# A change to a kernel

A Trainium2 kernel in Tile for eight cores. Each change is traced through the code before it is run; then its result is given, and at the end why.

## The inputs

From the reference program:

~~~python
D_MODEL = 1024
BATCH = 1
SEQ = 512
DEPTH = 2
D_FF = 2816
EPS = 1e-6
FOURIER_GROUPS = 8
FOURIER_GROUP_DIM = 128
FOURIER_WIDTH = FOURIER_GROUPS * FOURIER_GROUP_DIM
DIL_PAIRS = ((128, 1), (512, 4), (2048, 16))
DIL_HEADS_PER_GROUP = 2
DIL_HEAD_DIM = 64
DIL_HEADS = DIL_HEADS_PER_GROUP * len(DIL_PAIRS)
DIL_WIDTH = DIL_HEADS * DIL_HEAD_DIM
DIL_OUT_WIDTH = DIL_HEADS_PER_GROUP * DIL_HEAD_DIM
DIFF_HEADS = 4
DIFF_HEAD_DIM = 64
DIFF_QK_WIDTH = DIFF_HEADS * 2 * DIFF_HEAD_DIM
DIFF_V_DIM = 2 * DIFF_HEAD_DIM
DIFF_V_WIDTH = DIFF_HEADS * DIFF_V_DIM
SUBLN_EPS = 1e-5
Q_BLOCK = 128
IN_WIDTH = FOURIER_WIDTH + 3 * DIL_WIDTH + 2 * DIFF_QK_WIDTH + DIFF_V_WIDTH
N_BRANCHES = 3
NUM_BUCKETS = 32
MAX_DISTANCE = 1024
N_BIAS_HEADS = DIL_HEADS + DIFF_HEADS
NEG_INF = -1e30
kernel_name = "hybrid_gated_fourier_dilated_diff_encoder"
_drawn_inputs = setup_float32
def setup_float32(seed: int = 0) -> dict:
    key = jax.random.key(0)
    ks = jax.random.split(key, 26)
    def nrm(k, shape, fan_in):
        return jax.random.normal(k, shape, jnp.float32) * (fan_in ** -0.5)
    def gain(k, shape):
        return 1.0 + 0.05 * jax.random.normal(k, shape, jnp.float32)
    L = DEPTH
    return {
        "x": jax.random.normal(ks[0], (BATCH, SEQ, D_MODEL), jnp.float32),
        "g_ffn1": gain(ks[1], (L, D_MODEL)),
        "w_ffn1_gate": nrm(ks[2], (L, D_MODEL, D_FF), D_MODEL),
        "w_ffn1_up": nrm(ks[3], (L, D_MODEL, D_FF), D_MODEL),
        "w_ffn1_down": nrm(ks[4], (L, D_FF, D_MODEL), D_FF),
        "g_mix": gain(ks[5], (L, D_MODEL)),
        "w_in": nrm(ks[6], (L, D_MODEL, IN_WIDTH), D_MODEL),
        "w_gate": nrm(ks[7], (L, D_MODEL, N_BRANCHES * D_MODEL), D_MODEL),
        "b_gate": 0.02 * jax.random.normal(ks[8], (L, N_BRANCHES * D_MODEL), jnp.float32),
        "w_br_a": nrm(ks[9], (L, FOURIER_WIDTH, D_MODEL), FOURIER_WIDTH),
        "w_br_b": nrm(ks[10], (L, DIL_OUT_WIDTH, D_MODEL), DIL_OUT_WIDTH),
        "w_br_c": nrm(ks[11], (L, DIFF_V_WIDTH, D_MODEL), DIFF_V_WIDTH),
        "w_out": nrm(ks[12], (L, D_MODEL, D_MODEL), D_MODEL),
        "lam_q1": 0.1 * jax.random.normal(ks[13], (L, DIFF_HEAD_DIM), jnp.float32),
        "lam_k1": 0.1 * jax.random.normal(ks[14], (L, DIFF_HEAD_DIM), jnp.float32),
        "lam_q2": 0.1 * jax.random.normal(ks[15], (L, DIFF_HEAD_DIM), jnp.float32),
        "lam_k2": 0.1 * jax.random.normal(ks[16], (L, DIFF_HEAD_DIM), jnp.float32),
        "subln_g": gain(ks[17], (L, DIFF_V_DIM)),
        "rel_bias": 0.5 * jax.random.normal(ks[18], (NUM_BUCKETS, N_BIAS_HEADS), jnp.float32),
        "g_ffn2": gain(ks[19], (L, D_MODEL)),
        "w_ffn2_gate": nrm(ks[20], (L, D_MODEL, D_FF), D_MODEL),
        "w_ffn2_up": nrm(ks[21], (L, D_MODEL, D_FF), D_MODEL),
        "w_ffn2_down": nrm(ks[22], (L, D_FF, D_MODEL), D_FF),
        "g_final": gain(ks[23], (D_MODEL,)),
    }
def setup_float32(seed=0):
    import zlib
    import numpy as np
    out = dict(_drawn_inputs(seed))
    spreads = {}
    factors = {'b_gate': 8.0, 'lam_q1': 3.32, 'lam_k1': 2.879, 'lam_q2': 3.246, 'lam_k2': 3.84}
    for name, (base, spread) in spreads.items():
        noise = np.random.default_rng([zlib.crc32(name.encode()), seed]).standard_normal(out[name].shape)
        drawn = base * np.exp(spread * noise) if base else spread * noise
        out[name] = __import__('jax').numpy.asarray(drawn.astype(out[name].dtype))
    for name, factor in factors.items():
        out[name] = (out[name] * factor).astype(out[name].dtype)
    return out
def setup_inputs():
    return {k: jnp.asarray(v).astype(jnp.bfloat16) for k, v in setup_float32(0).items()}
~~~

## The kernel

This version passes the check below. Parts that the changes do not touch are left out, as marked.

~~~python
import math
import numpy as np
import ml_dtypes
import concourse.bass as bass
from concourse import mybir
BF = mybir.dt.bfloat16
F32 = mybir.dt.float32
ACT = mybir.ActivationFunctionType
ALU = mybir.AluOpType
AX = mybir.AxisListType
GROUPS = [list(range(8))]
ALLC = ("core_a", "core_b", "hbm")
S, D, DFF, L = 512, 1024, 2816, 2
FL = DFF // 8
NH = 2
TW = 32
NEG = -1e30
LEAD = 2.0
WARM = {(1, 1, 0): 12, (4, 1, 0): 12, (5, 1, 0): 4, (5, 1, 16): 6}
SPLIT = {"1": (1, 1), "2": (0, 1), "4": (1, 1), "5": (0, 1)}
WARM0 = 20
FFN_PRIO = {"silu": (8,), "ffn": (4, 1, 9, 0), "yp": (9,), "order": (3, 3, 1, 0), "start": (8, 7, 3, 6, 1)}
ORDERS = [
# ... lines 24 to 28 left out
PRIO = [
# ... lines 30 to 41 left out
def input_shard_spec():
    return {
        "w_ffn1_gate": (None, None, ALLC),
        "w_ffn1_up": (None, None, ALLC),
        "w_ffn1_down": (None, ALLC, None),
        "w_ffn2_gate": (None, None, ALLC),
        "w_ffn2_up": (None, None, ALLC),
        "w_ffn2_down": (None, ALLC, None),
        "w_out": (None, ALLC, None),
    }
class Sched:
    LAT = {"PE": 0.2, "ACT": 0.2, "DVE": 0.14, "POOL": 0.0, "DMA": 0.7, "LD": 2.0, "ST": 1.0}
    def __init__(self):
        self.free = {e: 0.0 for e in self.LAT}
        self.tasks, self.ev, self.n = [], {}, 0
        self.slots = {"g": [0.0] * 8}
        self.cur = None
        self.t = 0.0
    def spawn(self, gen, prio, at=0.0):
        t = {"k": (prio, self.n), "gen": gen, "ready": at, "pend": at, "op": None, "ev": None, "same": None}
        self.n += 1
        self.tasks.append(t)
        self.advance(t)
    def rel(self, pool):
        t = self.cur
        self.slots[pool].append(max(t["ready"], t["pend"]))
    def advance(self, t):
        while True:
# ... lines 70 to 72 left out
            except StopIteration:
                self.tasks.remove(t)
                return
            if r[0] == "ev":
                if r[1] not in self.ev:
                    t["ev"], t["op"] = r[1], None
                    return
                t["ready"] = max(t["ready"], self.ev[r[1]])
            elif r[0] in ("set", "post"):
                self.ev[r[1]] = max(t["ready"], t["pend"])
                if r[0] == "set":
                    t["ready"] = self.ev[r[1]]
                    t["same"] = None
                for o in list(self.tasks):
                    if o["ev"] == r[1]:
                        o["ev"] = None
                        o["ready"] = max(o["ready"], self.ev[r[1]])
                        self.advance(o)
                self.cur = t
# ... lines 92 to 96 left out
            else:
                t["op"] = r
                return
    def start(self, t):
        e = t["op"][0]
        ready = t["ready"]
        if e == "PE" and t["same"] == "PE":
            ready -= self.LAT["PE"]
        s = max(ready, self.free["DMA" if e == "LD" else e])
        for f in t["op"][2:]:
            if f in self.slots:
                if not self.slots[f]:
                    return None
                s = max(s, min(self.slots[f]))
        return s
    def run(self):
        while self.tasks:
            best, key = None, None
            for t in self.tasks:
                if t["op"] is None:
                    continue
                s = self.start(t)
                if s is not None and (key is None or (round(s, 2), t["k"]) < key):
                    best, key = t, (round(s, 2), t["k"])
            t, s = best, self.start(best)
            e, dur, flags = t["op"][0], t["op"][1], t["op"][2:]
            for f in flags:
                if f in self.slots:
                    self.slots[f].remove(min(self.slots[f]))
            self.t = s
            self.free["DMA" if e == "LD" else e] = s + dur
            done = s + dur + self.LAT[e]
            t["pend"] = max(t["pend"], done)
            if "nw" in flags:
                t["same"] = None
                t["ready"] = max(t["ready"], s)
            else:
                t["ready"], t["same"] = done, e
            t["op"] = None
            self.advance(t)
def PE(cols, *flags):
    return ("PE", cols / 1950.0, *flags)
def A(n, *flags):
    return ("ACT", 0.06 + n * 0.00084, *flags)
def V(n, *flags):
    return ("DVE", 0.07 + n * 0.00103, *flags)
def EV(*name):
    return ("ev", name)
def SET(*name):
    return ("set", name)
def POST(*name):
    return ("post", name)
def _bucket(rel):
    rel = np.asarray(rel)
    half, max_exact = 16, 8
    ret = np.where(rel > 0, half, 0)
    n = np.abs(rel)
    nf = np.maximum(n, 1).astype(np.float32)
    large = max_exact + (
        np.log(nf / np.float32(max_exact)) / np.float32(math.log(1024 / max_exact)) * np.float32(half - max_exact)
    ).astype(np.int32)
    large = np.minimum(large, half - 1)
    return ret + np.where(n < max_exact, n, large)
def _consts():
    b16 = ml_dtypes.bfloat16
# ... lines 162 to 165 left out
    g = np.arange(128)
    ang = 2 * np.pi * ((g[:, None] * g[None, :]) % 128) / 128
    cg = np.concatenate([np.cos(ang), np.sin(ang)], 1) / 16
    s = np.arange(512)
    ang = 2 * np.pi * ((s[:, None] * s[None, :257]) % 512) / 512
    cs = np.stack([np.cos(ang), -np.sin(ang)], 0) / 16
    cs[1, :, 256] = 0.0
    cs = cs.reshape(2, 4, 128, 257).transpose(2, 0, 1, 3).reshape(128, 2056)
    def seg(dist, valid, n):
        oh = np.zeros((33, n), np.float32)
        bk = _bucket(dist)
        for j in range(len(dist)):
            if valid[j]:
                oh[bk[j], j] = 1.0
            else:
                oh[32, j] = NEG
        return oh
    d = np.arange(1024) - 511
    oh_d = seg(d, np.ones(1024, bool), 1024)
# ... lines 185 to 189 left out
    oh = np.concatenate([oh_d, oh_0, oh_1, oh_2], 1)
    return eye.astype(b16), cg.astype(b16), cs.astype(b16), oh.astype(b16)
def kernel(tc, ins, outs):
    nc = tc.nc
# ... lines 194 to 204 left out
    sc = Sched()
    issued = []
    sends = []
    def exchange(dst, src, stream, **pattern):
        with tc.collective(replica_groups=GROUPS, shared_outs=[dst], sems=1, stream=stream) as c:
            inc = c.remote_dma_broadcast_einops(dst, src, remote_sem=c.sems[0], **pattern)
            if sends:
                tc.add_manual_dep(
                    c.last_trigger.ins, sends[-1].ins.name,
                    mybir.DependencyInfo(mybir.DependencyClass.NoSync, mybir.DependencyReason.DATA),
                    reason="order of sends",
                )
            sends.append(c.last_trigger)
            c.wait_inc(c.sems[0], inc, acquire=[dst])
    def mm(out, lhsT, rhs, start, stop):
        issued.append((sc.t, nc.tensor.matmul(out, lhsT=lhsT, rhs=rhs, start=start, stop=stop)))
    def tr(out, in_, idn):
        issued.append((sc.t, nc.tensor.transpose(out, in_, idn)))
    with ExitStack() as es:
        cp = es.enter_context(tc.sbuf_pool(name="const", bufs=1))
        wp = es.enter_context(tc.sbuf_pool(name="wts", bufs=1))
        ap = es.enter_context(tc.sbuf_pool(name="act", bufs=1))
        xp = es.enter_context(tc.sbuf_pool(name="xch", bufs=1))
        dp = es.enter_context(tc.tile_pool(name="dram", bufs=1, space=bass.MemoryType.DRAM))
        ps = es.enter_context(tc.psum_pool(name="ps", bufs=8))
        def ct(name, shape, dt=BF):
            return cp.tile(shape, dt, name=name)
        def gps(shape=(128, 512), dt=F32):
            return ps.tile(list(shape), dt, name="g")
        dps = tps = gps
        xt = ap.tile([128, 4, 1024], BF, name="xt", tag="ux")
# ... lines 236 to 271 left out
        W = {}
        chain, paced = [], [False]
        def wdma(out, in_):
            d = sp.dma_start(out=out, in_=in_)
            chain.append(d)
            if not paced[0]:
                if len(chain) > 8:
                    tc.add_manual_dep(
# ... lines 280 to 282 left out
                    )
                return
            while len(issued) > 1 and issued[1][0] < sc.t - LEAD:
                issued.pop(0)
            if issued and issued[0][0] < sc.t - LEAD:
                tc.add_manual_dep(
# ... lines 289 to 292 left out
        def piece(nbytes, run, out, in_):
            slow = 1.0 if paced[0] or len(chain) < 8 else 1.3
            yield ("LD", nbytes * slow / (360e3 if run >= 512 else 180e3), "nw")
            wdma(out, in_)
        def load_ffn(l, i):
            wg = wp.tile([128, 8, FL], BF, name="wg", bufs=2)
            wu = wp.tile([128, 8, FL], BF, name="wu", bufs=2)
            wd = wp.tile([128, 3, 1024], BF, name="wd", bufs=2)
            W["ffn", l, i] = (wg, wu, wd)
            n = 2 if (l, i) != (0, 1) else 4
            for c in range(0, 8, n):
                for t, nm in ((wg, "gate"), (wu, "up")):
                    src = ins[f"w_ffn{i}_{nm}"][l].rearrange("(c p) n -> p c n", p=128)
                    yield from piece(128 * n * FL * 2, 704, t[:, c:c + n], src[:, c:c + n])
            yield POST("wgu", l, i)
            if (l, i) == (0, 1):
# ... lines 309 to 312 left out
            for c in range(2):
                yield from piece(256e3, 2048, wd[:, c, :], src[c * 128:(c + 1) * 128])
            yield from piece(192e3, 2048, wd[0:96, 2, :], src[256:352])
            yield POST("wd", l, i)
        def load_tables():
            for h in range(NH):
                yield from piece(140e3, 2048, xrow[h * 32:(h + 1) * 32, :], x_in[0, bass.ds(pid * 32 + h * 256, 32), :])
            yield POST("xrow")
            par = pid % 2
            cls = pid % 4
            yield from piece(140e3, 2048, oh[:, 0:OH0], oh_d[:, bass.ds((1 - par) * 128, 896)])
            yield from piece(140e3, 2048, oh[:, OH0:OH1], oh_d[:, bass.ds((3 - cls) + 1024, 1024)])
            yield from piece(140e3, 2048, oh[:, OH1:OHE], oh_d[:, 2052:2564])
            yield POST("tab")
        def load_mix(l):
            wi = ins["w_in"][l]
            def cols(dst, off, n):
                step = 4 if n == 128 else 8
                for c in range(0, 8, step):
                    yield from piece(
                        step * n * 256, n * 2, dst[:, c:c + step],
                        wi[c * 128:(c + step) * 128, bass.ds(off, n)].rearrange("(c p) n -> p c n", p=128),
                    )
# ... lines 336 to 339 left out
            wk = w["k"] = wp.tile([128, 8, 128], BF, name="wk")
            yield from cols(wk[:], hd * 128 + C4, 128)
            wq = w["q"] = wp.tile([128, 8, 128], BF, name="wq")
            yield from cols(wq[:], hd * 128 + C3, 128)
            yield POST("wkq", l)
            wv = w["v"] = wp.tile([128, 8, 128], BF, name="wv")
            yield from cols(wv[:], hd * 128 + C5, 128)
            yield POST("wv", l)
            wb = w["b"] = wp.tile([128, 8, 576], BF, name="wb")
# ... lines 349 to 352 left out
            wf = w["f"] = wp.tile([128, 8, 128], BF, name="wf")
            yield from cols(wf[:], pid * 128, 128)
            yield POST("wf", l)
            wgt = w["g"] = wp.tile([128, 3, 8, 128], BF, name="wgt")
# ... lines 357 to 372 left out
            wa = w["a"] = wp.tile([128, 8, 128], BF, name="wa")
# ... lines 374 to 378 left out
            wbb = w["bb"] = wp.tile([64, 2, 128], BF, name="wbb")
            yield from piece(32e3, 256, wbb[:], ins["w_br_b"][l][:, bass.ds(pid * 128, 128)].rearrange("(c p) n -> p c n", p=64))
            wc = w["c"] = wp.tile([128, 4, 128], BF, name="wc")
            yield from piece(128e3, 256, wc[:], ins["w_br_c"][l][:, bass.ds(pid * 128, 128)].rearrange("(c p) n -> p c n", p=128))
            wo = w["o"] = wp.tile([128, 1, 1024], BF, name="wo")
            yield from piece(256e3, 2048, wo[:, 0, :], ins["w_out"][l])
            yield POST("wo", l)
        def loader():
            yield from load_ffn(0, 1)
            yield from load_tables()
            yield from load_mix(0)
            paced[0] = True
            yield from load_ffn(0, 2)
            yield EV("ffndone", 0)
            yield from load_ffn(1, 1)
            yield EV("mixdone", 0)
            yield from load_mix(1)
            yield EV("ffndone", 2)
            yield from load_ffn(1, 2)
        gT = ct("gT", [128, 64], F32)
        bgh = ct("bgh", [128, 6], F32)
        u_all = xp.tile([128, NH, 8, 8, TW], BF, name="u")
        xo = {}
        def rsqrt(dst, src, scale, eps, shape, nm):
            yield ("ACT", 2 * (0.15 + shape[1] * 0.00084) + 0.1)
            v = ap.tile(shape, F32, name=nm + "v")
            nc.scalar.activation(out=v[:], in_=src, func=ACT.Ln, scale=scale, bias=epsc[eps][0:shape[0]])
            nc.scalar.activation(out=dst, in_=v[:], func=ACT.Exp, scale=-0.5)
        def sigmoid(e, n):
            yield ("DVE", 0.2)
            nc.vector.tensor_scalar_min(out=e, in0=e, scalar1=1e16)
            yield A(n)
            nc.scalar.activation(out=e, in_=e, func=ACT.Ln, bias=1.0)
            yield A(n)
            nc.scalar.activation(out=e, in_=e, func=ACT.Exp, scale=-1.0)
        def start_gains():
            yield PE(64, "g")
            p = gps([128, 16], BF)
            tr(p[:], gfirst[:], eye[0:16, 0:16])
            yield V(16)
            nc.vector.tensor_copy(out=gT[:, 0:16], in_=p[:])
            sc.rel("g")
            yield SET("gT")
        def more_gains():
            yield PE(64, "g")
            p = gps([128, 48], BF)
            tr(p[:], grow[:], eye[0:48, 0:48])
            yield V(48)
            nc.vector.tensor_copy(out=gT[:, 16:64], in_=p[:])
            sc.rel("g")
            yield V(6)
            nc.vector.tensor_scalar(out=bgh[:], in0=gT[:, 58:64], scalar1=-1.0, scalar2=None, op0=ALU.mult)
        def first_norm(h):
            if h == 1:
                yield EV("x1")
            ss = ap.tile([128, 2], F32, name=f"fss{h}")
            j0 = ap.tile([128, 1024], BF, name=f"junk{h}", tag="tg0" if h == 0 else "tg2")
            j1 = ap.tile([128, 1024], BF, name=f"junkb{h}", tag="tg1" if h == 0 else "rc0s")
# ... lines 437 to 440 left out
            nc.vector.tensor_tensor_reduce(
                out=j1[:], in0=xs[:, 1], in1=xs[:, 1], scale=1.0, scalar=0.0, op0=ALU.mult, op1=ALU.add, accum_out=ss[:, 1:2]
            )
            yield ("join",)
            r = ap.tile([128, 2], F32, name=f"fr{h}")
            yield from rsqrt(r[:], ss[:], 1.0 / D, 1e-6, [128, 2], f"fs{h}")
            for b in range(2):
                yield ("DVE", 0.4, "nw") if b == 0 else ("DVE", 0.4)
                nc.vector.tensor_scalar(out=xs[:, b], in0=xs[:, b], scalar1=r[:, b:b + 1], scalar2=None, op0=ALU.mult)
            yield EV("gT")
            for c2 in range(4):
# ... lines 452 to 457 left out
                def evac(pt, c2):
                    for c in range(2):
                        cc = c2 * 2 + c
                        src = pt[:, c].rearrange("p b (r w) -> p (b r) w", w=TW)
                        if c2 % 2 == 0:
                            yield A(256, "nw")
                            nc.scalar.activation(out=u_all[:, h, :, cc, :], in_=src, func=ACT.Copy, scale=gT[:, cc:cc + 1])
                        else:
                            yield V(256, "nw")
                            nc.vector.tensor_scalar(out=u_all[:, h, :, cc, :], in0=src, scalar1=gT[:, cc:cc + 1], scalar2=None, op0=ALU.mult)
                    sc.rel("g")
                    yield SET("fe", h, c2)
                yield ("spawn", evac(pt, c2), 1)
            for c2 in range(4):
                yield EV("fe", h, c2)
            yield SET("u", 0, h, 0)
        def own_x():
            yield EV("xrow")
            yield PE(512, "g")
            xps = tps([128, 8, 64], BF)
            for c in range(8):
                tr(xps[:, c, :], xrow[:, c * 128:(c + 1) * 128], eye[0:64, 0:64])
            for h in range(NH):
                yield V(256, "nw")
                xo[-1, h] = ap.tile([128, 8, TW], F32, name=f"xo{h}", bufs=2)
                nc.vector.tensor_copy(out=xo[-1, h][:], in_=xps[:, :, h * TW:(h + 1) * TW])
            sc.rel("g")
            yield SET("own")
        GROW = [0, 16, 32, 8, 24, 40, 48]
        def u_part(h, w0, wn):
            return u_all[:, h].rearrange("p r c w -> p (r c w)")[:, 64 * w0:64 * (w0 + wn)].rearrange("p (r c w) -> p r c w", r=8, c=8)
        def parts(stage, h):
            return ((0, TW // 2), (TW // 2, TW // 2)) if SPLIT.get(str(stage), (0, 0))[h] else ((0, TW),)
        def backs(h, kt, wd, scale, stage):
            yp = ap.tile([128, 64 * TW], BF, name=f"yp{h}")
            rc = xp.tile([128, 64 * TW], BF, name=f"rc{h}")
            for w0, wn in parts(stage, h):
                part = [t[:, 64 * w0:64 * (w0 + wn)].rearrange("p (s c w) -> p s c w", s=8, c=8) for t in (yp, rc)]
                yield ("spawn", back(h, kt, wd, scale, stage, w0, wn, *part), 0)
        def back(h, kt, wd, scale, stage, w0, wn, yp, rc):
            part = "" if wn == TW else f"w{w0}"
            ws = slice(w0, w0 + wn)
            n = len(kt)
            def evac(c, k, pd, on_dve):
                dst = yp[:, :, c:c + k, :].rearrange("p s c w -> p c s w")
                if on_dve:
                    yield V(8 * wn * k)
                    nc.vector.tensor_copy(out=dst, in_=pd[:])
                else:
                    yield A(8 * wn * k)
                    nc.scalar.copy(out=dst, in_=pd[:])
                sc.rel("g")
                yield SET("yp", stage, h, w0, c)
            chunks = ((0, 2, 0), (2, 2, 0), (4, 2, 0), (6, 1, 0), (7, 1, 1)) if wn == TW else ((0, 2, 0), (2, 2, 1), (4, 2, 0), (6, 2, 1))
            for c, k, on_dve in chunks:
                yield PE(8 * wn * n * k, "g")
                pd = gps([128, k, 8, wn])
                for ci in range(k):
                    for j, (ht, rows) in enumerate(kt):
                        mm(
                            pd[:, ci], wd[0:rows, j, (c + ci) * 128:(c + ci + 1) * 128],
                            ht.rearrange("p (s w) -> p s w", w=TW)[:, :, ws], j == 0, j == n - 1,
                        )
                yield ("spawn", evac(c, k, pd, on_dve), FFN_PRIO["yp"][0])
            for c, _, _ in chunks:
                yield EV("yp", stage, h, w0, c)
            yield ("POOL", 0.6)
            exchange(
                rc.rearrange("p s c w -> p s (c w)"), yp.rearrange("p s c w -> p s (c w)"), f"s{h}{part}",
                rearrange="R p S f -> S p R f",
            )
            warm = WARM.get((stage, h, w0), 0)
            if warm:
                yield PE(0, "g", "nw")
                sm = tps([128, 8, wn])
                yield ("spawn", keep_warm(sm[:].rearrange("p c w -> p (c w)"), warm, "warm", stage, h, w0), 9)
            yield ("DMA", 1.46 * wn / TW)
            yield SET("a2a", stage, h, w0)
            if warm:
                yield EV("warm", stage, h, w0)
                yield PE(64 * wn)
            else:
                yield PE(64 * wn, "g")
                sm = tps([128, 8, wn])
            for r in range(8):
                mm(sm[:], ident, rc[:, r], r == 0 and not warm, r == 7)
            yield EV("own")
            yield V(8 * wn)
            if (stage, h) not in xo:
                xo[stage, h] = ap.tile([128, 8, TW], F32, name=f"xo{h}", bufs=2)
            xn = xo[stage, h][:, :, ws]
            nc.vector.scalar_tensor_tensor(
                out=xn, in0=sm[:], scalar=scale, in1=xo[stage - 1, h][:, :, ws], op0=ALU.mult, op1=ALU.add
            )
            sc.rel("g")
            g0 = GROW[stage + 1]
            xg = ap.tile([128, 8, wn], F32, name=f"xg{h}{part}")
            yield V(8 * wn, "nw")
            nc.vector.tensor_tensor(
                out=xg[:], in0=xn, in1=gT[:, g0:g0 + 8].unsqueeze(2).broadcast_to([128, 8, wn]), op=ALU.mult
            )
            yield A(8 * wn)
            sq = ap.tile([128, 8, wn], BF, name=f"sq{h}{part}")
# ... lines 561 to 565 left out
            r = ap.tile([128, wn], F32, name=f"r{h}{part}")
            yield from rsqrt(r[:], ss[:], 1.0 / D, 1e-6, [128, wn], f"rs{h}{part}")
            sc.rel("g")
            yield V(8 * wn)
            if stage < 5:
                xb = ap.tile([128, 8, wn], BF, name=f"xn{h}{part}")
                nc.vector.tensor_tensor(
                    out=xb[:], in0=xg[:], in1=r[:].unsqueeze(1).broadcast_to([128, 8, wn]), op=ALU.mult
                )
                yield ("POOL", 0.6)
                exchange(
                    u_part(h, w0, wn).rearrange("p r c w -> p r (c w)"), xb[:].rearrange("p c w -> p (c w)"), f"s{h}{part}",
                    repeat="R p f -> S p R f",
                )
                yield ("DMA", 1.46 * wn / TW)
                yield SET("u", stage + 1, h, w0)
                return
            xb = ap.tile([128, 2, wn, 4], BF, name=f"xl{h}{part}")
            nc.vector.tensor_tensor(
                out=xb[:].rearrange("p q w j -> p j q w"), in0=xg[:].rearrange("p (j q) w -> p j q w", q=2),
                in1=r[:].unsqueeze(1).unsqueeze(1).broadcast_to([128, 4, 2, wn]), op=ALU.mult,
            )
            m = 4 * wn
# ... lines 589 to 593 left out
            fin = ap.tile([m, 256], BF, name=f"fin{h}{part}")
# ... lines 595 to 597 left out
            rf = xp.tile([m, 8, 256], BF, name=f"rf{h}{part}", tag={0: "rA0", TW // 2: "rA1"}.get(h * (w0 + TW // 2), "rf"))
            exchange(rf[:], fin[:], f"s{h}{part}", repeat="R p f -> S p R f")
            yield ("DMA", 1.46 * wn / TW)
            yield ("ST", 0.4)
            nc.sync.dma_start(
                out=out[0, h * 256:(h + 1) * 256].rearrange("(r p) (j d) -> (p j) r d", p=TW, j=4)[4 * w0:4 * (w0 + wn)],
                in_=rf[:],
            )
            yield ("DMA", 1.46 * wn / TW)
        def ffn(l, i, stage):
            if stage == 0:
# ... lines 609 to 612 left out
            for h in range(NH):
                for w0, _ in parts(stage - 1, h):
                    yield EV("u", stage, h, w0)
                yield EV("wgu", l, i)
                wg, wu, wd = W["ffn", l, i]
                hT = ap.tile([128, 3, 256], BF, name=f"hT{h}")
                def silu(f, m, pg, pu):
                    yield A(256)
                    th = ap.tile([128, 256], F32, name="th", bufs=3)
                    nc.scalar.activation(out=th[0:m], in_=pg[0:m], func=ACT.Exp, scale=-1.0)
                    yield from sigmoid(th[0:m], 256)
                    yield V(256)
                    sl = ap.tile([128, 256], F32, name="sl", bufs=3)
                    nc.vector.tensor_tensor(out=sl[0:m], in0=th[0:m], in1=pg[0:m], op=ALU.mult)
                    sc.rel("g")
                    yield EV("up", stage, h, f)
                    yield V(256)
                    nc.vector.tensor_tensor(out=hT[0:m, f], in0=sl[0:m], in1=pu[f][0:m], op=ALU.mult)
                    sc.rel("g")
                    yield SET("hT", stage, h, f)
                pu = {}
                def moving(c):
                    if len(parts(stage - 1, h)) == 1:
                        return u_all[:, h, :, c, :]
                    two = u_all[:, h].rearrange("p r c w -> p (r c w)").rearrange("p (q r c w) -> p q r c w", q=2, r=8, c=8)
                    return two[:, :, :, c, :].rearrange("p q r w -> p r q w")
                for f, up in ORDERS[FFN_PRIO["order"][2 * l + i - 1]]:
                    m = min(128, FL - f * 128)
                    first = stage == 0 and h == 0 and f == 0 and not up
                    if first:
                        yield PE(2048)
                        p = first_p
                    else:
                        yield PE(2048, "g")
                        p = gps([128, 256])
                    for c in range(8):
                        mm(p[0:m], (wu if up else wg)[:, c, f * 128:f * 128 + m], moving(c), c == 0 and not first, c == 7)
                    if up:
                        pu[f] = p
                        yield SET("up", stage, h, f)
                    else:
                        yield ("spawn", silu(f, m, p, pu), FFN_PRIO["silu"][0])
                kt = [(hT[0:min(128, FL - f * 128), f], min(128, FL - f * 128)) for f in range(3)]
                for f in range(3):
                    yield EV("hT", stage, h, f)
                yield EV("wd", l, i)
                if h == 1:
                    yield SET("ffndone", stage)
                yield ("spawn", backs(h, kt, wd, 0.5, stage), 0)
        def keep_warm(p, n, *event):
            for j in range(n):
                yield PE(256, "nw")
                mm(p, idle[:, 0:128], idle[:, 0:p.shape[-1]], j == 0, False)
            yield SET(*event)
        HD = ct("HD", [128, 2, 512])
        HB = ct("HB", [128, 768])
        lamb = ct("lamb", [128, 2], F32)
        def tables():
            yield EV("tab")
            wrow = ap.tile([1, OHE], BF, name="wrow")
            for a, e, j in ((0, 512, 0), (512, OH0, 0), (OH0, 1408, 1), (1408, OH1, 1), (OH1, OH2, 2), (OH2, OHE, 3)):
                yield PE(e - a, "g")
                pw = gps([1, e - a])
                mm(pw[:], rb[:, j:j + 1], oh[:, a:e], True, True)
                yield A(e - a)
                nc.scalar.copy(out=wrow[:, a:e], in_=pw[:])
                sc.rel("g")
            yield ("LD", 0.05)
            scr = dp.tile([1, OHE], BF, name="scr")
            nc.sync.dma_start(out=scr[:], in_=wrow[:])
            base = scr[:]
            def hankel(off, step, n):
                return bass.AP(tensor=base.tensor, offset=base.offset + off, ap=[[step, 128], [1, n]])
            yield V(256)
            lf = ct("lf", [1, 2, 128], F32)
            for j in range(2):
                nc.vector.tensor_tensor(out=lf[:, j, :], in0=lamr[:, 2 * j, :], in1=lamr[:, 2 * j + 1, :], op=ALU.mult)
            yield V(256)
            ls = ct("ls", [1, 2, 2], F32)
            nc.vector.tensor_reduce(out=ls[:], in_=lf[:].rearrange("p a (l n) -> p a l n", l=2), axis=AX.X, op=ALU.add)
            yield A(4)
            le = ct("le", [1, 2, 2], F32)
# ... lines 695 to 699 left out
            for l in range(2):
                nc.vector.tensor_scalar(
                    out=lm[:, l:l + 1], in0=lm[:, l:l + 1], scalar1=-(0.8 - 0.6 * math.exp(-0.3 * l)), scalar2=None, op0=ALU.add
                )
            onef = ct("onef", [1, 128], F32)
# ... lines 705 to 713 left out
            for t, n in ((HD[:, 0], 512), (HD[:, 1], 512), (HB[:, 0:512], 512), (HB[:, 512:768], 256)):
                yield PE(n, "g")
                p = gps([128, n])
                mm(p[:], rev, t, True, True)
                yield A(n)
                nc.scalar.activation(out=t, in_=p[:], func=ACT.Copy, scale=-1.0)
                sc.rel("g")
            yield PE(64, "g")
            pl = tps([128, 2])
            mm(pl[:], onef[:], lm[:], True, True)
            yield V(2)
            nc.vector.tensor_copy(out=lamb[:], in_=pl[:])
            sc.rel("g")
            yield SET("tables")
        def add_bias(lg, nb, low):
            nc.vector.tensor_tensor_reduce(
                out=lg[:], in0=lg[:], in1=nb, scale=1.0, scalar=3e38, op0=ALU.add, op1=ALU.min, accum_out=low
            )
        def mixer(l, stage):
            yield EV("u", stage, 0, 0)
            ux = ap.tile([128, 8, 512], BF, name="ux", tag="ux")
            uc = ap.tile([128, 8, 128], BF, name="uc")
            kT = ap.tile([128, 512], BF, name="kT")
            qT = ap.tile([128, 2, 128], BF, name="qT")
            k0 = ap.tile([128, 512], BF, name="k0")
            vB = ap.tile([128, 6, 64], BF, name="vB")
            vD = ap.tile([128, 4, 128], BF, name="vD")
            fT = ap.tile([128, 512], BF, name="fT")
            Bm = ap.tile([128, 4, 256], BF, name="Bm")
            tg = [ap.tile([128, 512], F32, name=f"tg{b}") for b in range(3)]
            mT = ap.tile([128, 512], BF, name="mT")
            rA = [xp.tile([128, 8, 256], BF, name=f"rA{h}") for h in range(NH)]
            rB = xp.tile([64, 8, 128], BF, name="rB")
            rC = [xp.tile([128, 8, 128], BF, name=f"rC{h}") for h in range(NH)]
            vcls = vpid % 4
            w = W["mix", l]
            def proj(wt, h, m=128):
                p = dps([128, 256])
                for c in range(8):
                    mm(p[0:m], wt[:, c], u_all[:, h, :, c, :], c == 0, c == 7)
                return p
            def spread(h):
                yield EV("u", stage, h, 0)
                yield V(512)
                nc.vector.tensor_copy(
                    out=uc[:, :, h * 64:(h + 1) * 64].rearrange("p c (r w) -> p c r w", r=8),
                    in_=u_all[:, h].rearrange("p r c (w k) -> p c r w k", k=4)[:, :, :, :, bass.ds(vcls, 1)]
                    .rearrange("p c r w k -> p c r (w k)"),
                )
                yield SET("uc", l, h)
                for q in range(2):
                    yield V(512)
                    o = h * 256 + q * 128
                    nc.vector.tensor_copy(
                        out=ux[:, :, o:o + 128].rearrange("p c (r w) -> p c r w", r=4),
                        in_=u_all[:, h, 4 * q:4 * q + 4].rearrange("p r c w -> p c r w"),
                    )
                    yield SET("ux", l, 2 * h + q)
            def kq(h):
# ... lines 773 to 776 left out
                def ek(p):
                    yield A(256)
                    nc.scalar.copy(out=kT[:, h * 256:(h + 1) * 256], in_=p[:])
                    sc.rel("g")
                    yield SET("kT", l, h)
# ... lines 782 to 786 left out
                yield A(128)
                nc.scalar.activation(out=qT[:, h], in_=p[:], func=ACT.Copy, scale=-0.125)
                sc.rel("g")
                yield SET("qT", l, h)
            def vals(h):
                yield EV("wv", l)
                for j in range(2 * h, 2 * h + 2):
# ... lines 794 to 796 left out
                    for c in range(8):
                        mm(pv[:], ux[:, c, j * 128:(j + 1) * 128], w["v"][:, c, :], c == 0, c == 7)
                    def ev(j, pv):
                        yield V(128)
                        nc.vector.tensor_copy(out=vD[:, j, :], in_=pv[:])
                        sc.rel("g")
                        yield SET("v", l, j)
                    yield ("spawn", ev(j, pv), PRIO[l]["vals"][h])
            def four_in(h):
                yield EV("u", stage, h, 0)
                yield EV("wf", l)
                yield PE(2048, "g")
                p = proj(w["f"], h)
                yield A(256)
                nc.scalar.copy(out=fT[:, h * 256:(h + 1) * 256], in_=p[:])
                sc.rel("g")
                yield SET("fT", l, h)
# ... lines 814 to 831 left out
            def gates(h):
                yield EV("u", stage, h, 0)
                for b in range(3):
# ... lines 835 to 837 left out
                    def eg(b, p):
                        yield A(256)
                        nc.scalar.activation(
                            out=tg[b][:, h * 256:(h + 1) * 256], in_=p[:], func=ACT.Exp, scale=-1.0,
                            bias=bgh[:, 3 * l + b:3 * l + b + 1],
                        )
                        sc.rel("g")
                        yield from sigmoid(tg[b][:, h * 256:(h + 1) * 256], 256)
                        yield SET("tg", l, h, b)
                    yield ("spawn", eg(b, p), 5)
            def diff(jq):
# ... lines 849 to 856 left out
                dg = ap.tile([128, 2, 128], BF, name="dg", bufs=2)
                Ps = [ap.tile([128, 512], BF, name=f"P{m}", bufs=2) for m in range(2)]
                def soft(m, lg):
                    yield V(512)
                    mx = ap.tile([128, 1], F32, name=f"mx{m}", bufs=2)
                    add_bias(lg, HD[:, jq], mx[:])
                    yield A(720)
                    sm = ap.tile([128, 1], F32, name=f"sm{m}", bufs=2)
                    nc.scalar.activation(out=Ps[m][:], in_=lg[:], func=ACT.Exp, scale=-1.0, bias=mx[:], accum_out=sm[:])
                    sc.rel("g")
                    yield V(1)
                    rc = ap.tile([128, 1], F32, name=f"rcp{m}", bufs=2)
                    nc.vector.reciprocal(out=rc[:], in_=sm[:])
                    yield V(128)
                    if m == 0:
                        nc.vector.tensor_scalar(out=dg[:, 0], in0=ident, scalar1=rc[:], scalar2=None, op0=ALU.mult)
                    else:
                        nc.vector.tensor_scalar(
                            out=dg[:, 1], in0=ident, scalar1=rc[:], scalar2=lamb[:, l:l + 1], op0=ALU.mult, op1=ALU.mult
                        )
                    yield SET("P", l, jq, m)
# ... lines 878 to 884 left out
                aT = ap.tile([128, 4, 128], BF, name="aT", bufs=2)
                def ea(k, pt):
                    if k == 0:
                        yield V(256)
                        nc.vector.tensor_copy(out=aT[:, 0:2], in_=pt[:])
                    else:
                        yield A(256)
                        nc.scalar.copy(out=aT[:, 2:4], in_=pt[:])
                    sc.rel("g")
                    yield SET("aT", l, jq, k)
# ... lines 895 to 911 left out
                sqd = ap.tile([128, 128], F32, name="sqd")
                ssd = ap.tile([128, 1], F32, name=f"ssd{jq}")
                nc.scalar.activation(out=sqd[:], in_=po[:], func=ACT.Square, accum_out=ssd[:])
                rr = ap.tile([128, 1], F32, name=f"rr{jq}")
                yield from rsqrt(rr[:], ssd[:], 1.0 / 128, 1e-5, [128, 1], f"sl{jq}")
                yield V(180)
                on = ap.tile([128, 128], BF, name="on", bufs=2)
                nc.vector.tensor_scalar(out=on[:], in0=po[:], scalar1=rr[:], scalar2=0.2 + 0.6 * math.exp(-0.3 * l), op0=ALU.mult, op1=ALU.mult)
                sc.rel("g")
                yield PE(128, "g")
# ... lines 922 to 924 left out
                oT = ap.tile([128, 128], BF, name="oT", bufs=2)
                nc.scalar.activation(out=oT[:], in_=pt2[:], func=ACT.Copy, scale=gT[:, 56 + l:57 + l])
                sc.rel("g")
                yield ("POOL", 0.6)
# ... lines 929 to 933 left out
            def merge(jq):
                yield EV("wo", l)
                yield EV("rC", l, jq)
                yield EV("tg", l, jq, 2)
                hs = slice(jq * 256, (jq + 1) * 256)
                def gated(p, b, nm):
                    t = ap.tile([128, 256], F32, name=nm, bufs=2)
                    nc.vector.tensor_tensor(out=t[:], in0=p[:], in1=tg[b][:, hs], op=ALU.mult)
                    sc.rel("g")
                    return t
                yield PE(1024, "g")
                p = gps([128, 256])
                for h4 in range(4):
                    mm(p[:], w["c"][:, h4, :], rC[jq][:, 2 * h4:2 * h4 + 2, :].rearrange("p a b -> p (a b)"), h4 == 0, h4 == 3)
                yield V(256)
                m2 = gated(p, 2, "m2")
                yield EV("rA", l, jq)
                yield EV("tg", l, jq, 0)
                yield PE(2048, "g")
                p = gps([128, 256])
                for r in range(8):
                    mm(p[:], w["a"][:, r, :], rA[jq][:, r, :], r == 0, r == 7)
                yield V(256)
                m0 = gated(p, 0, "m0")
                yield V(256)
                m02 = ap.tile([128, 256], F32, name="m02", bufs=2)
                nc.vector.tensor_tensor(out=m02[:], in0=m0[:], in1=m2[:], op=ALU.add)
                yield EV("rB", l)
                yield EV("tg", l, jq, 1)
                yield PE(512, "g")
                p = gps([128, 256])
                for sl in range(2):
                    mm(
                        p[:], w["bb"][:, sl, :], rB[:, sl * 4:(sl + 1) * 4, jq * 64:(jq + 1) * 64].rearrange("p r i -> p i r"),
                        sl == 0, sl == 1,
                    )
                yield V(256)
                m1 = gated(p, 1, "m1")
                yield V(256)
                nc.vector.tensor_tensor(out=mT[:, hs], in0=m02[:], in1=m1[:], op=ALU.add)
                yield ("spawn", backs(jq, [(mT[:, hs], 128)], w["o"], 1.0, stage), 0)
                if jq == 1:
                    yield SET("mixdone", l)
            qk = ap.tile([128, 3, 128], BF, name="qk")
            def qkc(h):
                yield EV("uc", l, h)
                yield EV("wb", l)
                cs_ = slice(h * 64, (h + 1) * 64)
                def eq(j, pq):
                    if j == 0:
                        yield A(64)
                        nc.scalar.activation(out=qk[:, 0, cs_], in_=pq[:], func=ACT.Copy, scale=-0.125)
                    elif j == 1:
                        yield V(64)
                        nc.vector.tensor_scalar(out=qk[0:64, 1, cs_], in0=pq[0:64], scalar1=-0.125, scalar2=None, op0=ALU.mult)
                        yield V(64)
                        nc.vector.tensor_copy(out=qk[64:128, 1, cs_], in_=pq[64:128])
                    else:
                        yield A(64)
                        nc.scalar.copy(out=qk[0:64, 2, cs_], in_=pq[0:64])
                    sc.rel("g")
                    yield SET("qk", l, h, j)
                for j, (a, m) in enumerate(((128, 128), (256, 128), (384, 64))):
                    yield PE(512, "g")
                    pq = gps([128, 64])
                    for c in range(8):
                        mm(pq[0:m], w["b"][:, c, a:a + m], uc[:, c, cs_], c == 0, c == 7)
                    yield ("spawn", eq(j, pq), 2)
# ... lines 1002 to 1014 left out
            def dil():
# ... lines 1016 to 1024 left out
                mx2 = ap.tile([128, 3], F32, name="mx2")
                lgs = []
                for j, (a, n, rows, qj, key) in enumerate((
                    (0, 512, slice(0, 64), 0, k0[0:64]), (512, 128, slice(64, 128), 0, qk[64:128, 1, :]),
                    (640, 128, slice(0, 64), 1, qk[0:64, 2, :]),
                )):
                    yield PE(n, "g")
                    lg = gps([128, n])
                    mm(lg[:], qk[rows, qj, :], key, True, True)
                    lgs.append((lg, a, n))
                    def mxj(j, lg, a, n):
                        yield V(n)
                        add_bias(lg, HB[:, a:a + n], mx2[:, j:j + 1])
                        yield SET("mx", l, j)
# ... lines 1039 to 1042 left out
                mxb = ap.tile([128, 1], F32, name="mxb")
                nc.vector.tensor_reduce(out=mxb[:], in_=mx2[:], axis=AX.X, op=ALU.min)
                PB = ap.tile([128, 768], BF, name="PB")
                sb2 = ap.tile([128, 3], F32, name="sb2")
                for j, (lg, a, n) in enumerate(lgs):
                    yield A(n + 200)
                    nc.scalar.activation(out=PB[:, a:a + n], in_=lg[:], func=ACT.Exp, scale=-1.0, bias=mxb[:], accum_out=sb2[:, j:j + 1])
                    sc.rel("g")
                yield V(3)
                sbs = ap.tile([128, 1], F32, name="sbs")
                nc.vector.reduce_sum(out=sbs[:], in_=sb2[:], axis=AX.X)
                yield V(1)
                rbs = ap.tile([128, 1], F32, name="rbs")
                nc.vector.reciprocal(out=rbs[:], in_=sbs[:])
                yield V(128)
                dgb = ap.tile([128, 128], BF, name="dgb")
                nc.vector.tensor_scalar(out=dgb[:], in0=ident, scalar1=rbs[:], scalar2=None, op0=ALU.mult)
                PT = ap.tile([128, 6, 128], BF, name="PT")
                for a, n in ((0, 3), (3, 3)):
# ... lines 1062 to 1065 left out
                    def ep(a, n, pt):
                        if a == 0:
                            yield A(n * 128)
                            nc.scalar.copy(out=PT[:, a:a + n, :], in_=pt[:])
                        else:
                            yield V(n * 128)
                            nc.vector.tensor_copy(out=PT[:, a:a + n, :], in_=pt[:])
                        sc.rel("g")
                        yield SET("PT", l, a)
# ... lines 1075 to 1085 left out
                yb = ap.tile([64, 128], BF, name="yb")
# ... lines 1087 to 1092 left out
            def channels(h):
                yield EV("fT", l, h)
                yield EV("cs", l)
                yield PE(512, "g")
                pb = gps([128, 2, 256])
                for ji in range(2):
                    j = h * 2 + ji
                    mm(pb[:, ji], fT[:, j * 128:(j + 1) * 128], cg[:], True, True)
                yield A(512)
                nc.scalar.copy(out=Bm[:, h * 2:h * 2 + 2, :], in_=pb[:])
                sc.rel("g")
                yield SET("Bm", l, h)
            def positions():
# ... lines 1106 to 1108 left out
                for q in (1, 0):
# ... lines 1110 to 1113 left out
                    if q == 1:
                        def es(py):
                            yield A(257)
                            nc.scalar.copy(out=sn[:], in_=py[:])
                            sc.rel("g")
                            yield SET("sn", l)
                        sn = ap.tile([128, 257], F32, name="sn")
                        yield ("spawn", es(py), PRIO[l]["positions"][0])
                yield EV("sn", l)
                for h in range(NH):
                    yield V(256)
                    ya = ap.tile([128, 256], BF, name=f"ya{h}")
                    if h == 0:
                        nc.vector.tensor_tensor(out=ya[:], in0=py[:, 0:256], in1=sn[:, 0:256], op=ALU.add)
                    else:
                        nc.vector.tensor_tensor(out=ya[:, ::-1], in0=py[:, 1:257], in1=sn[:, 1:257], op=ALU.subtract)
                        sc.rel("g")
                    yield ("spawn", send_a(h, ya), PRIO[l]["positions"][0])
            def send_a(h, ya):
                yield ("POOL", 0.6)
                exchange(rA[h][:], ya[:], f"a{h}", repeat="R p f -> S p R f")
                yield ("DMA", 1.46)
                yield SET("rA", l, h)
            pr = PRIO[l]
            for h in range(NH):
                for f in (spread, kq, diff, kv0, four_in, vals, gates, qkc, channels):
                    yield ("spawn", f(h), pr[f.__name__][h])
# ... lines 1141 to 1158 left out
~~~

## The check

Each version is built for the chip and then run in the instruction-level simulator with its race detector on. The run must end, and the outputs must be finite and agree with the reference within bounds. A version can fail by a data race, a semaphore race, a deadlock, NaN or inf, wrong values, a read of memory that it has not written, or a refusal by the build. The simulator fills memory that was never written with NaN and refuses most reads of bytes that still belong to an earlier tile. Tile gives a tile its slot at its first write; tiles of one tag take their slots in the order in which the code first writes them, while other ready work may be reordered; a deadlock over slots is found when the kernel is built. The race detector takes semaphore waits and drains, with what follows from them, as order. Queue order serves between TensorE's matmuls and transposes, except in the row-tile case below; on another engine it does not order a compute instruction's write after an earlier compute instruction's read, whatever the distance. It also counts as data races, when nothing orders them, two engines on one PSUM bank and 32-partition quadrant, reads included; two matmuls from different row tiles of one tiling mode into one bank and quadrant; and two Pool instructions in which different Q7 cores both read or both write the same 16 partitions, the cores being counted from each operand's start partition. A wait on an engine's compute instruction covers its earlier compute instructions. Most reads of SBUF or PSUM bytes last written under another tensor's name are refused, padding included.

## Change 1, to the kernel above

~~~diff
--- before.py
+++ after.py
@@ -488,14 +488,16 @@
             return u_all[:, h].rearrange("p r c w -> p (r c w)")[:, 64 * w0:64 * (w0 + wn)].rearrange("p (r c w) -> p r c w", r=8, c=8)
         def parts(stage, h):
             return ((0, TW // 2), (TW // 2, TW // 2)) if SPLIT.get(str(stage), (0, 0))[h] else ((0, TW),)
-        def backs(h, kt, wd, scale, stage):
+        def backs(h, kt, wd, scale, stage, event=None):
             yp = ap.tile([128, 64 * TW], BF, name=f"yp{h}")
             rc = xp.tile([128, 64 * TW], BF, name=f"rc{h}")
             for w0, wn in parts(stage, h):
                 part = [t[:, 64 * w0:64 * (w0 + wn)].rearrange("p (s c w) -> p s c w", s=8, c=8) for t in (yp, rc)]
-                yield ("spawn", back(h, kt, wd, scale, stage, w0, wn, *part), 0)
-        def back(h, kt, wd, scale, stage, w0, wn, yp, rc):
+                yield ("spawn", back(h, kt, wd, scale, stage, w0, wn, *part, event), 0)
+        def back(h, kt, wd, scale, stage, w0, wn, yp, rc, event):
             part = "" if wn == TW else f"w{w0}"
+            if event:
+                yield EV(*event, w0)
             ws = slice(w0, w0 + wn)
             n = len(kt)
             def evac(c, k, pd, on_dve):
@@ -516,7 +518,7 @@
                     for j, (ht, rows) in enumerate(kt):
                         mm(
                             pd[:, ci], wd[0:rows, j, (c + ci) * 128:(c + ci + 1) * 128],
-                            ht.rearrange("p (s w) -> p s w", w=TW)[:, :, ws], j == 0, j == n - 1,
+                            ht(w0, wn), j == 0, j == n - 1,
                         )
                 yield ("spawn", evac(c, k, pd, on_dve), FFN_PRIO["yp"][0])
             for c, _, _ in chunks:
@@ -652,7 +654,10 @@
                         yield SET("up", stage, h, f)
                     else:
                         yield ("spawn", silu(f, m, p, pu), FFN_PRIO["silu"][0])
-                kt = [(hT[0:min(128, FL - f * 128), f], min(128, FL - f * 128)) for f in range(3)]
+                def rows(f):
+                    m = min(128, FL - f * 128)
+                    return lambda w0, wn: hT[0:m, f].rearrange("p (s w) -> p s w", w=TW)[:, :, w0:w0 + wn], m
+                kt = [rows(f) for f in range(3)]
                 for f in range(3):
                     yield EV("hT", stage, h, f)
                 yield EV("wd", l, i)
@@ -741,7 +746,7 @@
             fT = ap.tile([128, 512], BF, name="fT")
             Bm = ap.tile([128, 4, 256], BF, name="Bm")
             tg = [ap.tile([128, 512], F32, name=f"tg{b}") for b in range(3)]
-            mT = ap.tile([128, 512], BF, name="mT")
+            mT = ap.tile([128, NH, 2, 8, TW // 2], BF, name="mT")
             rA = [xp.tile([128, 8, 256], BF, name=f"rA{h}") for h in range(NH)]
             rB = xp.tile([64, 8, 128], BF, name="rB")
             rC = [xp.tile([128, 8, 128], BF, name=f"rC{h}") for h in range(NH)]
@@ -967,11 +972,19 @@
                         p[:], w["bb"][:, sl, :], rB[:, sl * 4:(sl + 1) * 4, jq * 64:(jq + 1) * 64].rearrange("p r i -> p i r"),
                         sl == 0, sl == 1,
                     )
-                yield V(256)
-                m1 = gated(p, 1, "m1")
-                yield V(256)
-                nc.vector.tensor_tensor(out=mT[:, hs], in0=m02[:], in1=m1[:], op=ALU.add)
-                yield ("spawn", backs(jq, [(mT[:, hs], 128)], w["o"], 1.0, stage), 0)
+                def token_part(t, q):
+                    return t.rearrange("p (s q w) -> p q s w", q=2, s=8)[:, q]
+                ev = ("mT", l, jq)
+                kt = [(lambda w0, wn: mT[:, jq, w0 * 2 // TW], 128)]
+                yield ("spawn", backs(jq, kt, w["o"], 1.0, stage, ev), 0)
+                for q in range(2):
+                    yield V(128)
+                    m1 = ap.tile([128, 8, TW // 2], F32, name="m1", bufs=2)
+                    nc.vector.tensor_tensor(out=m1[:], in0=token_part(p[:], q), in1=token_part(tg[1][:, hs], q), op=ALU.mult)
+                    yield V(128)
+                    nc.vector.tensor_tensor(out=mT[:, jq, q], in0=token_part(m02[:], q), in1=m1[:], op=ALU.add)
+                    yield SET(*ev, q * TW // 2)
+                sc.rel("g")
                 if jq == 1:
                     yield SET("mixdone", l)
             qk = ap.tile([128, 3, 128], BF, name="qk")
~~~

### Trace

1. Hunks in the diff's order.
   - `backs`/`back` take `event`. `back` yields `EV(*event, w0)` before its first `PE`. The tiles `yp{h}`, `rc{h}` and the streams keep their names.
   - The down `mm` now takes `ht(w0, wn)`, a call made when the chunk is issued, in place of a view built beforehand.
   - In `ffn`, `kt` holds pairs `(lambda, m)` made by `rows(f)`. The lambda names `hT`.
   - `mT` changes from `[128, 512]` to `[128, 2, 2, 8, 16]`, which is the same 1024 bytes per partition.
   - In `merge`, `backs` is spawned before `mT` is written. `m1` becomes two `[128, 8, 16]` F32 tiles of tag `m1`, and one `sc.rel("g")` follows the loop.

2. Do the events of the mixer match? `SPLIT["1"]` and `SPLIT["4"]` are `(1, 1)`, so both mixer stages have parts (0, 16) and (16, 16). `SET(*ev, q * TW // 2)` gives 0*32//2 = 0 and 1*32//2 = 16. `EV(*event, w0)` waits for `("mT", l, jq, 0)` and `("mT", l, jq, 16)`. Every waited name is set once, and `l` and `jq` keep stages and halves apart.

3. Does the mixer lambda pick the right half? `w0 * 2 // TW` is 0 for w0 = 0 and 32//32 = 1 for w0 = 16. The lambda sits inside `(lambda ..., 128)`, so its body ends at the comma and the tuple has two members. `jq` is a parameter of one `merge` call and `mT` is bound once in one `mixer` call. Neither is rebound, so the late call gives the intended slice.

4. Are the shapes and tokens right? `token_part` maps 256 columns as s*32 + q*16 + w and gives `[128, 8, 16]`. The old `ht.rearrange("p (s w) -> p s w", w=TW)[:, :, ws]` took the same columns for ws = 0:16 and 16:32. `mT[:, jq, q]` is `[128, 8, 16]`, and `pd[:, ci]` is `[128, 8, 16]` for wn = 16. Operands and output agree on the first and the last chunk.

5. Is each instruction of the new pair legal? The first `tensor_tensor` reads `p` from PSUM and `tg[1]` from SBUF, so it has one PSUM input, and the Trainium skill's PSUM page allows at most one on VectorE. The second reads `m02` and `m1` from SBUF, both from partition 0, and writes bf16 to SBUF. The read of `m1` follows its write on the same engine; Tile generates the semaphores. Two `m1` buffers suffice, because each tile is consumed by the next instruction.

6. Could the early spawn issue `back` before `mT` exists? `back` stops at its `EV` before any `PE`, and `SET` for q = 0 comes after the write of `mT[:, jq, 0]` has been issued. `advance` then resumes the waiter. The write therefore precedes the `mm` in code order. `p` is released once, by the `sc.rel("g")` after both reads, where `gated` released it before, so the modelled slot count balances.

7. Now the `ffn` lambda. `return lambda w0, wn: hT[0:m, f]...[:, :, w0:w0 + wn], m` is a pair. `m` and `f` are locals of one `rows` call and are safe. `hT`, however, is not a local of `rows`. It is the variable of the `ffn` generator, bound by `hT = ap.tile([128, 3, 256], BF, name=f"hT{h}")` inside `for h in range(NH)`. The old `kt` evaluated `hT[0:..., f]` at once. Question: is `hT` rebound before the last `ht(w0, wn)` of h = 0?

8. Run `ffn` at stage 0, h = 0. After `EV("hT", 0, 0, f)` for f = 0, 1, 2 and `EV("wd", 0, 1)` it yields `("spawn", backs(0, kt, ...), 0)`. `spawn` calls `advance` on the new task: `backs` spawns `back`, whose `event` is None, and `back` stops at its first `yield PE(8 * wn * n * k, "g")`. The `mm` calls stand after that yield, so no `ht` has been called. The branch for "spawn" inside `advance` is among the lines left out; every use in the printed code has the parent carry on after it.

9. `ffn` then enters h = 1. `parts(-1, 1)` is `((0, 32),)`, so it yields `EV("u", 0, 1, 0)`, then `EV("wgu", 0, 1)`, already met for h = 0, then binds `hT` to the new tile `hT1`. Does the `u` event hold it back? `first_norm(1)` sets it; it waits for `x1` and `gT` and for nothing of the h = 0 FFN in the printed lines. Meanwhile h = 0 has run six groups of `PE(2048)`, about 1.05 us each, plus the silu chains and the wait for `wd`. The line posting `x1` is left out, but the event should normally be set by then. If so, `advance` passes it without returning to `run`, and `hT` is rebound before the first chunk.

10. Follow the first chunk of `back` for h = 0: c = 0, k = 2, j = 0..2. Each `ht(0, 32)` now yields `hT1[0:m, f]`. Has anything written `hT1`? Its only writer is `silu` of h = 1, through `out=hT[0:m, f]`, after a gate group and an up group of h = 1. The down chunks total 8*3*256 = 6144 columns, about 3.2 us, at priority 0. The reads are therefore issued, in code order, before any writer of `hT1`. At stage 0 no tile of that tag has ever been written.

11. Would a late `u` for h = 1 save the kernel? It would have to lag through all five chunks of h = 0, and the same at stages 2, 3 and 5, where every call binds a fresh `hT1`. At those stages h = 0 also spends six groups before its down projection, while the h = 1 chain proceeds by itself. Such luck four times is implausible. For h = 1 itself `hT` is not rebound afterwards, so that half reads its own tile.

12. What form does the failure take? The matmul names `hT1`, whose slot comes only at its first write, which is later in the code. There is no earlier write for a dependency to wait on. The operand is thus memory that nothing has written, or at stages 2, 3 and 5 the earlier `hT1` tile's bytes. Wrong sums or NaN would be consequences of the same read.

13. Weighing: the mixer's new layout, events and releases close. The lazily evaluated `hT` does not: h = 0's down projection reads `hT1` before its first write, at stage 0 already. The forecast is a refused read of unwritten memory; a build complaint about the same tile is the next likeliest form.

Verdict before the run: it reads memory that it has not written, or goes out of bounds (chance of passing: 4 in 100).

### Result

The version read memory that it had not written, or went out of bounds.

~~~text
concourse.bass_interp.WorkerFailure: Worker process crashed during simulation: 1 (exit code 1), 2 (exit code 1), 3 (exit code 1), 4 (exit code 1), 5 (exit code 1), 6 (exit code 1), 7 (exit code 1), 8 (exit code 1)
Worker 1 raised RuntimeError: Attempt to read data for sbuf tensor hT1_380 (id: 52) accessed memory that's uninitialized
(The other workers' errors are in this exception's `raised`, and on stderr.)
~~~

## Trying a fix

Step 7 of the trace found this fault, and steps 10 and 12 its form: `hT1_380` in the message is a tile of the name `hT1`, read uninitialized by the h = 0 down projection through the late lambda of `rows`. A repair must bind each half's own tile when `kt` is built; the mixer's lambda rebinds nothing.

~~~diff
--- before.py
+++ after.py
@@ -655,8 +655,8 @@
                     else:
                         yield ("spawn", silu(f, m, p, pu), FFN_PRIO["silu"][0])
-                def rows(f):
+                def rows(f, hT):
                     m = min(128, FL - f * 128)
                     return lambda w0, wn: hT[0:m, f].rearrange("p (s w) -> p s w", w=TW)[:, :, w0:w0 + wn], m
-                kt = [rows(f) for f in range(3)]
+                kt = [rows(f, hT) for f in range(3)]
                 for f in range(3):
                     yield EV("hT", stage, h, f)
~~~

`rows(f, hT)` makes the tile a local of each call, so the chunks of h = 0 read `hT0` after its three `hT` events, with the same columns as the old view. No tile or byte is added. What could still show is a second fault in the mixer part, which the first one hid: the early spawn of `backs`, the new layout of `mT`, or the single release of `p`. Steps 2 to 6 checked these, so a pass is likely. Chance of passing: 88 in 100.

The patched version passed the check.

The pass confirms that the unwritten read came through the late `hT`, and that the mixer's new layout, events and release pass in the simulator; the patched version was not run on a chip. It does not show which chunk read `hT1`. The patch cures the fault: each lambda keeps its own half's tile, still sliced late by `w0`. It adds no order and gives up nothing of the change.

## Why change 1 failed

The rule that decides the case is Python's late binding: a name that a lambda does not own is looked up when the lambda runs, not when it is made. It comes from the language and the code, and the patch, which changes only that lookup, bears it out. Before the change the list `kt` sliced `hT` at once, while h = 0's tile was bound, so a later rebinding could not reach it.

A chip would be harmed too: h = 0's down projection would use leftover bytes and never its own `hT0` in those chunks (not run).

The trace in hindsight. Steps 7 to 10 decided it, and they hold. The recounts hold: 8*3*256 = 6144 columns, and 6144/1950 is about 3.2 us. Step 8 rested on the left-out spawn branch of `advance`, and step 9 on the unseen line posting `x1`; both were said.

To carry over. When a generator-based kernel replaces a ready-made operand view by a lambda that a spawned task calls later, check every name the lambda does not own for any rebinding between the making of the lambda and its call, here `hT` at the next h.
